# A change to a kernel

A Trainium2 kernel in Tile for eight cores. Each change is traced through the code before it is run; then its result is given, and at the end why.

## The reference

~~~python
import jax, jax.numpy as jnp
from jax import lax
import numpy as np
D_MODEL = 2048
BATCH = 1
SEQ = 512
DEPTH = 1
CHUNK = 64
FOX_HEADS = 8
FOX_HEAD_DIM = 128
FOX_WIDTH = FOX_HEADS * FOX_HEAD_DIM
Q_BLOCK = 128
FORGET_BIAS_INIT = 3.0
POOL_WINDOWS = (2, 4, 8, 16)
POOL_GROUPS = len(POOL_WINDOWS)
POOL_WIDTH = 1024
POOL_GROUP_DIM = POOL_WIDTH // POOL_GROUPS
N_BRANCHES = 2
IN_SPLITS = (
    FOX_WIDTH,
    2 * FOX_WIDTH,
    3 * FOX_WIDTH,
    3 * FOX_WIDTH + FOX_HEADS,
    3 * FOX_WIDTH + FOX_HEADS + POOL_WIDTH,
)
IN_COLS = 3 * FOX_WIDTH + FOX_HEADS + POOL_WIDTH + N_BRANCHES * D_MODEL
PEER_HEADS = 8
PEER_KEYS = 128
PEER_EXPERTS = PEER_KEYS * PEER_KEYS
PEER_QUERY_DIM = 256
PEER_HALF = PEER_QUERY_DIM // 2
PEER_TOPK = 16
PEER_TOKEN_BLOCK = 128
RMS_EPS = 1e-6
kernel_name = "hybrid_fox_pool_peer_block"
def rms_norm(x, g):
    xf = x.astype(jnp.float32)
    y = xf * lax.rsqrt(jnp.mean(xf * xf, axis=-1, keepdims=True) + RMS_EPS)
    return (y * g.astype(jnp.float32)).astype(x.dtype)
def forgetting_attention(q, k, v, log_f):
    seq = q.shape[2]
    c = jnp.cumsum(log_f, axis=-1)
    scale = FOX_HEAD_DIM ** -0.5
    outs = []
    for blk in range(seq // Q_BLOCK):
        q0 = blk * Q_BLOCK
        q1 = q0 + Q_BLOCK
        qb = q[:, :, q0:q1]
        kb = k[:, :, :q1]
        vb = v[:, :, :q1]
        logits = jnp.einsum('bhqd,bhkd->bhqk', qb, kb,
                            preferred_element_type=jnp.float32) * scale
        logits = logits + (c[:, :, q0:q1, None] - c[:, :, None, :q1])
        causal = jnp.arange(q0, q1)[:, None] >= jnp.arange(q1)[None, :]
        logits = jnp.where(causal, logits, -jnp.inf)
        p = jax.nn.softmax(logits, axis=-1)
        outs.append(jnp.einsum('bhqk,bhkd->bhqd', p.astype(v.dtype), vb))
    return jnp.concatenate(outs, axis=2)
def multiscale_pool(p, w_groups, scale):
    b, s, _ = p.shape
    pg = p.reshape(b, s, POOL_GROUPS, POOL_GROUP_DIM).astype(jnp.float32)
    csum = jnp.cumsum(pg, axis=1)
    pos = jnp.arange(s)
    outs = []
    for gi, w in enumerate(POOL_WINDOWS):
        cs = csum[:, :, gi]
        lagged = jnp.pad(cs, ((0, 0), (w, 0), (0, 0)))[:, :s]
        count = jnp.minimum(pos + 1, w).astype(jnp.float32)[None, :, None]
        outs.append((cs - lagged) / count - pg[:, :, gi])
    mixed = jnp.stack(outs, axis=2).astype(p.dtype)
    mixed = jnp.einsum('bsgc,gcd->bsgd', mixed, w_groups)
    return mixed.reshape(b, s, POOL_WIDTH) * scale
def peer(xn, w_query, sub_keys_1, sub_keys_2, expert_u, expert_v):
    b, s, d = xn.shape
    t = b * s
    xt = xn.reshape(t, d)
    q = (xt @ w_query).reshape(t, PEER_HEADS, PEER_QUERY_DIM).astype(jnp.float32)
    q1, q2 = q[..., :PEER_HALF], q[..., PEER_HALF:]
    s1 = jnp.einsum('thd,hkd->thk', q1, sub_keys_1.astype(jnp.float32))
    s2 = jnp.einsum('thd,hkd->thk', q2, sub_keys_2.astype(jnp.float32))
    v1, i1 = lax.top_k(s1, PEER_TOPK)
    v2, i2 = lax.top_k(s2, PEER_TOPK)
    cand = (v1[..., :, None] + v2[..., None, :]).reshape(t, PEER_HEADS, PEER_TOPK * PEER_TOPK)
    cand_idx = (i1[..., :, None] * PEER_KEYS + i2[..., None, :]).reshape(
        t, PEER_HEADS, PEER_TOPK * PEER_TOPK)
    top_s, top_pos = lax.top_k(cand, PEER_TOPK)
    expert_idx = jnp.take_along_axis(cand_idx, top_pos, axis=-1)
    gates = jax.nn.softmax(top_s, axis=-1).astype(xn.dtype)
    def token_block(args):
        xb, idx, g = args
        u = jnp.take(expert_u, idx, axis=0)
        a = jnp.einsum('thkd,td->thk', u, xb)
        hid = jax.nn.gelu(a) * g
        vsel = jnp.take(expert_v, idx, axis=0)
        return jnp.einsum('thk,thkd->td', hid, vsel)
    nb = t // PEER_TOKEN_BLOCK
    out = lax.map(token_block, (
        xt.reshape(nb, PEER_TOKEN_BLOCK, d),
        expert_idx.reshape(nb, PEER_TOKEN_BLOCK, PEER_HEADS, PEER_TOPK),
        gates.reshape(nb, PEER_TOKEN_BLOCK, PEER_HEADS, PEER_TOPK),
    ))
    return out.reshape(b, s, d)
def setup_float32(seed: int = 0) -> dict:
    key = jax.random.key(0)
    ks = jax.random.split(key, 20)
    f32 = jnp.float32
    def nrm(k, shape, std):
        return jax.random.normal(k, shape, f32) * std
    return {
        "x": nrm(ks[0], (BATCH, SEQ, D_MODEL), 1.0),
        "norm1_g": 1.0 + nrm(ks[1], (DEPTH, D_MODEL), 0.02),
        "w_in": nrm(ks[2], (DEPTH, D_MODEL, IN_COLS), D_MODEL ** -0.5),
        "forget_bias": FORGET_BIAS_INIT + nrm(ks[3], (DEPTH, FOX_HEADS), 0.5),
        "q_norm_g": 1.0 + nrm(ks[4], (DEPTH, FOX_HEAD_DIM), 0.02),
        "k_norm_g": 1.0 + nrm(ks[5], (DEPTH, FOX_HEAD_DIM), 0.02),
        "pool_group_w": nrm(ks[6], (DEPTH, POOL_GROUPS, POOL_GROUP_DIM, POOL_GROUP_DIM),
                            POOL_GROUP_DIM ** -0.5),
        "pool_scale": 1.0 + nrm(ks[7], (DEPTH, POOL_WIDTH), 0.02),
        "w_branch_attn": nrm(ks[8], (DEPTH, FOX_WIDTH, D_MODEL), FOX_WIDTH ** -0.5),
        "w_branch_pool": nrm(ks[9], (DEPTH, POOL_WIDTH, D_MODEL), POOL_WIDTH ** -0.5),
        "w_out": nrm(ks[10], (DEPTH, D_MODEL, D_MODEL), D_MODEL ** -0.5),
        "norm2_g": 1.0 + nrm(ks[11], (DEPTH, D_MODEL), 0.02),
        "peer_w_query": nrm(ks[12], (DEPTH, D_MODEL, PEER_HEADS * PEER_QUERY_DIM), D_MODEL ** -0.5),
        "peer_sub_keys_1": nrm(ks[13], (DEPTH, PEER_HEADS, PEER_KEYS, PEER_HALF), PEER_HALF ** -0.5),
        "peer_sub_keys_2": nrm(ks[14], (DEPTH, PEER_HEADS, PEER_KEYS, PEER_HALF), PEER_HALF ** -0.5),
        "peer_expert_u": nrm(ks[15], (DEPTH, PEER_EXPERTS, D_MODEL), D_MODEL ** -0.5),
        "peer_expert_v": nrm(ks[16], (DEPTH, PEER_EXPERTS, D_MODEL), PEER_HEADS ** -0.5),
    }
def reference_float32(x, norm1_g, w_in, forget_bias, q_norm_g, k_norm_g, pool_group_w, pool_scale,
              w_branch_attn, w_branch_pool, w_out, norm2_g, peer_w_query, peer_sub_keys_1,
              peer_sub_keys_2, peer_expert_u, peer_expert_v):
    b, s, _ = x.shape
    for l in range(DEPTH):
        h = rms_norm(x, norm1_g[l])
        proj = h @ w_in[l]
        q, k, v, fl, pin, gl = jnp.split(proj, IN_SPLITS, axis=-1)
        q = rms_norm(q.reshape(b, s, FOX_HEADS, FOX_HEAD_DIM), q_norm_g[l]).transpose(0, 2, 1, 3)
        k = rms_norm(k.reshape(b, s, FOX_HEADS, FOX_HEAD_DIM), k_norm_g[l]).transpose(0, 2, 1, 3)
        v = v.reshape(b, s, FOX_HEADS, FOX_HEAD_DIM).transpose(0, 2, 1, 3)
        log_f = jax.nn.log_sigmoid(fl.astype(jnp.float32)
                                   + forget_bias[l].astype(jnp.float32)).transpose(0, 2, 1)
        attn = forgetting_attention(q, k, v, log_f)
        y_attn = attn.transpose(0, 2, 1, 3).reshape(b, s, FOX_WIDTH) @ w_branch_attn[l]
        y_pool = multiscale_pool(pin, pool_group_w[l], pool_scale[l]) @ w_branch_pool[l]
        gates = jax.nn.sigmoid(gl.astype(jnp.float32)).astype(x.dtype).reshape(
            b, s, N_BRANCHES, D_MODEL)
        merged = gates[:, :, 0] * y_attn + gates[:, :, 1] * y_pool
        x = x + merged @ w_out[l]
        x = x + peer(rms_norm(x, norm2_g[l]), peer_w_query[l], peer_sub_keys_1[l],
                     peer_sub_keys_2[l], peer_expert_u[l], peer_expert_v[l])
    return x
_drawn_inputs = setup_float32
def setup_float32(seed=0):
    import zlib
    import numpy as np
    out = dict(_drawn_inputs(seed))
    spreads = {}
    factors = {'norm1_g': 2.707,
     'q_norm_g': 6.212,
     'k_norm_g': 5.889,
     'pool_scale': 9.072,
     'norm2_g': 8.0}
    for name, (base, spread) in spreads.items():
        noise = np.random.default_rng([zlib.crc32(name.encode()), seed]).standard_normal(out[name].shape)
        drawn = base * np.exp(spread * noise) if base else spread * noise
        out[name] = __import__('jax').numpy.asarray(drawn.astype(out[name].dtype))
    for name, factor in factors.items():
        out[name] = (out[name] * factor).astype(out[name].dtype)
    return out
def setup_inputs():
    return {k: jnp.asarray(v).astype(jnp.bfloat16) for k, v in setup_float32(0).items()}
def reference(**inputs):
    out = reference_float32(**{k: v.astype(jnp.float32) for k, v in inputs.items()})
    return jax.tree.map(lambda v: v.astype(jnp.bfloat16), out)
~~~

## The kernel

This version passes the check below. Parts that the changes do not touch are left out, as marked.

~~~python
import ml_dtypes
import numpy as np
import concourse.bass as bass
from concourse import mybir
BF = mybir.dt.bfloat16
F32 = mybir.dt.float32
I32 = mybir.dt.int32
U32 = mybir.dt.uint32
ACT = mybir.ActivationFunctionType
OP = mybir.AluOpType
AX = mybir.AxisListType.X
R8 = [list(range(8))]
C8 = ("core_a", "core_b", "hbm")
EPS = 1e-6
NT = 4
NSLOT = 25
RESERVE = 6
GPACE = 4
LPACE = 3
LAT = 0.2
WINDOWS = (2, 4, 8, 16)
PRIO = {
    "h": (3.269, 0.845, 3.291, 6.398),
    "forget": 1.472,
    "attn": (1.642, 2.567, 5.846, 3.079),
    "y": (2.457, 1.775, 4.556, 3.075),
    "o": (2.37, 2.616, 2.695, 6.408),
    "query": (2.109, 0.855, 2.663, 3.572),
    "norm": (5.097, 1.486, 3.074, 5.1),
    "x": 1.077,
    "out": 0.863,
    "e": (-0.141, 1.003, 3.069, 1.496),
    "p2": (5.1, 3.375, 5.12, 4.722),
    "mv": 6.225,
    "gather": 6.474,
    "prep": (0.863, 2.304, 2.643),
    "u": (2.36, 2.557, 6.772, 6.242, 4.123, 1.482, 2.912, 0.95),
    "p": (2.187, 2.686, 3.385, 3.821),
    "gates": (6.587, 8.684, 2.457, 9.675),
    "a": (8.657, 8.461, 8.101, 8.267),
}
VPRIO = {
    "chain": (-0.151, 0.873, 0.873, 1.632),
    "x": 8.943,
    "out": 2.515,
    "u": 8.481,
    "e": (1.462, 1.472, 1.482, 1.492),
    "p2": (1.297, 3.811, 1.123, 2.525),
    "prep": (5.413, 5.413, 5.413),
    "query": (4.113, 1.107, 8.613, 4.324),
    "norm": (2.879, 3.054, 5.865, 6.235),
    "p": (-0.151, -0.151, 7.802, -0.151),
    "gates": (2.119, 8.091, 7.811, 0.96),
}
ORDER = """
x0 cb x1 x2 wgt0 x3 wgt1 wbp wm0 wm1 wm2 wm4 wm6 wm5 cb2 cf
wgr wm3 wfl sk1 wo xo u0 sk0 wq u1 u2 u3 wba u4 u5 u6 u7
""".split()
def input_shard_spec():
    return {
        "w_branch_attn": (None, None, C8),
        "w_branch_pool": (None, None, C8),
        "w_out": (None, None, C8),
        "peer_w_query": (None, None, C8),
        "peer_sub_keys_1": (None, C8, None, None),
        "peer_sub_keys_2": (None, C8, None, None),
        "peer_expert_u": (None, C8, None),
        "forget_bias": (None, C8),
    }
def _consts():
    cb = np.zeros((128, 128 * 3 + 12 * 128 + 16 * 48 + 512), np.float32)
    q = np.arange(128)
    cb[:, 0:128] = np.eye(128)
    cb[:, 128:256] = np.where(q[None, :] <= q[:, None], 0.0, -1e30)
    cb[:, 256:384] = q[None, :]
    m = np.zeros((128, 3, 4, 128), np.float32)
    for g, w in enumerate(WINDOWS):
        for t in range(128):
            for tp in range(max(0, t - w + 1), t + 1):
                m[tp, 0, g, t] = 1.0 / min(t + 1, w)
                m[tp, 1, g, t] = 1.0 / w
            for tp in range(t - w + 1, 0):
                m[tp + 128, 2, g, t] = 1.0 / w
            m[t, 0, g, t] -= 1.0
            m[t, 1, g, t] -= 1.0
    cb[:, 384:1920] = m.reshape(128, -1)
    sel = np.zeros((16, 48), np.float32)
    sel[np.arange(16), np.arange(16) + 16] = 1.0
    cb[:, 1920:2688] = sel.reshape(1, -1)
    for r in range(12):
        cb[r, 2688 + 128 * (r // 3) : 2816 + 128 * (r // 3)] = 1.0
    cf = np.zeros((128, 168), np.float32)
    cf[:, 0:128] = (q[None, :] >= q[:, None]).astype(np.float32)
    cf[:, 128:144] = np.arange(16)[None, :]
    cf[:16, 144:160] = np.eye(16)
    cf[:, 160] = q
    bf = ml_dtypes.bfloat16
    return cb.astype(bf), cf
class Sched:
    def __init__(self):
        self.free = {}
        self.ev = {}
        self.res = {}
        self.thr = []
        self.lastx = 0.0
        self.n = 0
    def add(self, prio, gen, vprio=None):
        self.n += 1
        t = {"p": prio, "v": prio if vprio is None else vprio, "n": self.n, "g": gen, "r": 0.0, "q": None}
        self.thr.append(t)
        self._next(t, None)
    def _next(self, t, val):
        while True:
            try:
                t["q"] = t["g"].send(val)
            except StopIteration:
                self.thr.remove(t)
                return
            val = None
            k = t["q"][0]
            if k == "set":
                self.ev[t["q"][1]] = t["r"]
            elif k == "rel":
                self.res[t["q"][1]].append((t["r"], t["q"][2] if len(t["q"]) > 2 else 0))
            elif k == "prio":
                t["p"] = t["q"][1]
            else:
                return
    def run(self):
        while self.thr:
            moved = False
            for t in sorted(self.thr, key=lambda t: t["p"]):
                k = t["q"][0]
                if k == "w" and t["q"][1] in self.ev:
                    t["r"] = max(t["r"], self.ev[t["q"][1]])
                    self._next(t, None)
                    moved = True
                    break
                if k == "acq" and len(self.res[t["q"][1]]) > (t["q"][2]() if len(t["q"]) > 2 else 0):
                    pool = self.res[t["q"][1]]
                    tok = min(pool)
                    pool.remove(tok)
                    t["r"] = max(t["r"], tok[0])
                    self._next(t, tok[1])
                    moved = True
                    break
            if moved:
                continue
            best = None
            cand = []
            for t in self.thr:
                k, c = t["q"][0], t["q"][1]
                if k in ("w", "acq"):
                    continue
# ... lines 155 to 192 left out
def kernel(tc, ins, outs):
# ... lines 194 to 198 left out
    V = ins["peer_expert_v"][0]
    E = mybir.EngineType
    from contextlib import ExitStack
    es = ExitStack()
    with es:
        W = es.enter_context(tc.sbuf_pool(name="W", bufs=1))
        T = es.enter_context(tc.sbuf_pool(name="T", bufs=2))
        PS = es.enter_context(tc.psum_pool(name="PS", bufs=1))
        BIG = es.enter_context(tc.sbuf_pool(name="BIG", bufs=1))
        VB = es.enter_context(tc.sbuf_pool(name="VB", bufs=1))
        es.enter_context(tc.manual_schedule(engines={E.PE, E.DVE, E.Activation, E.Pool, E.SP}))
        sch = Sched()
        NB = {"g": 3, "t": 2, "a": 2, "po": 1}
        for k, n in NB.items():
            sch.res[k] = [(0.0, 0)] * n
        def ps(tag, shape, dt=F32, name=None):
            return PS.tile(shape, dt, tag=tag, name=name or tag, bufs=NB[tag])
        cb = W.tile([128, 3200], BF, name="cb")
        cf = W.tile([128, 168], F32, name="cf")
        d_cb = nc.inline_tensor(cb_np, name="cst_bf")
        d_cf = nc.inline_tensor(cf_np, name="cst_f")
        gr = W.tile([48, 128], BF, name="gr")
        wm = BIG.tile([128, 16, 512], BF, name="wm", offset=0)
        wgt = BIG.tile([128, 16, 2, 256], BF, name="wgt", offset=16384)
        hT = [BIG.tile([128, 16, 128], BF, name=f"hT{j}", offset=32768 + 4096 * j) for j in range(NT)]
        xts = [BIG.tile([128, 2048], BF, name=f"xt{j}", offset=49152 + 4096 * j) for j in range(NT)]
        wfl = W.tile([128, 16, 1], BF, name="wfl")
        fb = W.tile([128, 1], BF, name="fb")
        sk = W.tile([128, 2, 128], BF, name="sk")
        wgr = VB.tile([128, 8, 256], BF, name="wgr", offset=0)
        wbp = VB.tile([128, 8, 256], BF, name="wbp", offset=4096)
        xo = VB.tile([128, 4, 256], BF, name="xo", offset=8192)
        wgT = VB.tile([128, 8, 256], BF, name="wgT", offset=12288)
        wba = VB.tile([128, 8, 256], BF, name="wba", offset=32768)
        wp = VB.tile([128, 8, 256], BF, name="wp", offset=36864)
        wo = VB.tile([128, 16, 256], BF, name="wo", offset=40960)
        wq = VB.tile([128, 16, 256], BF, name="wq", offset=49152)
        xw = [W.tile([128, 16, 16], BF, name=f"xw{j}") for j in range(NT)]
        xz = W.tile([128, 16, 48], BF, name="xz")
        ones_bf = W.tile([128, 1], BF, name="ones_bf")
        ones_f = W.tile([128, 128], F32, name="ones_f")
        gT = W.tile([128, 44], F32, name="gT")
        xTo = W.tile([128, 4, 2, 128], BF, name="xTo")
        kyT = W.tile([128, 2, 128], BF, name="kyT")
        kT = W.tile([128, 512], BF, name="kT")
        vp = [W.tile([128, 256], BF, name=f"vp{j}") for j in range(NT)]
        ident = cb[:, 0:128]
        mask = cb[:, 128:256]
        iota128 = cb[:, 256:384]
        M = cb[:, 384:1920].rearrange("p (k g t) -> p k g t", k=3, g=4)
        sel48 = cb[:, 1920:2688].rearrange("p (t s) -> p t s", t=16)
        selc = cb[:12, 2688:3200].rearrange("r (b t) -> r b t", b=4)
        tri = cf[:, 0:128]
        iota16 = cf[:, 128:144]
        idf16 = cf[:16, 144:160]
        iota_p = cf[:, 160:161]
        crow = W.tile([12, 128], BF, name="crow")
        mhalf = W.tile([128, 1], F32, name="mhalf")
        niota = W.tile([128, 1], F32, name="niota")
        warm = W.tile([128, 1], F32, name="warm")
        loads = []
        def paced(lst, i, pace):
            if i >= pace:
                tc.add_manual_dep(
                    lst[i].ins,
                    lst[i - pace].ins.name,
                    mybir.DependencyInfo(mybir.DependencyClass.Sync, mybir.DependencyReason.DATA),
                    reason="pace",
                )
# ... lines 268 to 276 left out
        def ld_wm(i):
            return (f"wm{i}", 3.1, wm[:, :, 128 * i : 128 * i + 128], w_in[:, :, bass.ds(1024 * i + pid * 128, 128)])
        def ld_pool(g):
            return (
                f"wm{3 + g}",
                0.9,
                wm[:, :, 384 + 32 * g : 416 + 32 * g],
                w_in[:, :, bass.ds(3080 + 256 * g + pid * 32, 32)],
            )
        def ld_gate(s):
            return (f"wgt{s}", 3.2, wgt[:, :, s, :], w_in[:, :, bass.ds(4104 + 2048 * s + pid * 256, 256)])
        LD = [
            ("x0", 1.6, xts[0][:], ins["x"][0, 0:128, :]),
            ("cb", 0.4, cb[:, 0:384], d_cb[:, 0:384]),
            ("x1", 1.6, xts[1][:], ins["x"][0, 128:256, :]),
            ("wgr", 1.6, wgr[:], ins["pool_group_w"][0].rearrange("g (h p) d -> p (g h) d", p=128)),
            ("wbp", 1.6, wbp[:], ins["w_branch_pool"][0].rearrange("(a p) c -> p a c", p=128)),
            ("x2", 1.6, xts[2][:], ins["x"][0, 256:384, :]),
            ("x3", 1.6, xts[3][:], ins["x"][0, 384:512, :]),
            ld_gate(0),
            ld_gate(1),
            ("wfl", 0.9, wfl[:], w_in[:, :, bass.ds(3072 + pid, 1)]),
            ("cf", 0.4, cf[:], d_cf[:, :]),
        ]
        LD += [ld_wm(0), ld_wm(1), ld_wm(2)] + [ld_pool(g) for g in range(4)]
        LD += [
            ("cb2", 1.8, cb[:, 384:], d_cb[:, 384:]),
            ("wba", 1.6, wba[:], ins["w_branch_attn"][0].rearrange("(a p) c -> p a c", p=128)),
            ("wo", 3.2, wo[:], ins["w_out"][0].rearrange("(a p) c -> p a c", p=128)),
            ("xo", 0.8, xo[:], ins["x"][0].rearrange("(a p) d -> p a d", p=128)[:, :, bass.ds(pid * 256, 256)]),
            ("sk0", 0.3, sk[:, 0, :], ins["peer_sub_keys_1"][0, 0]),
            ("sk1", 0.3, sk[:, 1, :], ins["peer_sub_keys_2"][0, 0]),
            ("wq", 3.2, wq[:], ins["peer_w_query"][0].rearrange("(a p) c -> p a c", p=128)),
        ]
        LD = {one[0]: one for one in LD}
        names = []
        def load(name, cost, o, i):
            if len(names) >= LPACE:
                yield "w", names[-LPACE]
            yield "LD", cost, name
            names.append(name)
            loads.append(nc.sync.dma_start(out=o, in_=i))
            paced(loads, len(loads) - 1, LPACE)
        def th_load():
            for one in ORDER:
                if one in LD:
                    yield from load(*LD[one])
                else:
                    slot = yield "acq", "ur"
                    yield from load_u(int(one[1:]), slot)
        def rsqrt(dst, src, n, w):
            a = T.tile([128, w], F32, name=f"rsa{w}")
            h = T.tile([128, w], F32, name=f"rsh{w}")
            b = T.tile([128, w], I32, name=f"rsb{w}")
# ... lines 331 to 344 left out
        def exchange(dst, src, repeat=None, rearrange=None):
            with tc.collective(replica_groups=R8, shared_outs=[dst], sems=1) as cc:
                inc = cc.remote_dma_broadcast_einops(
                    dst, src, remote_sem=cc.sems[0], repeat=repeat, rearrange=rearrange
                )
                cc.wait_inc(cc.sems[0], inc, acquire=[dst])
        AG = "R p f -> S p R f"
# ... lines 352 to 357 left out
        def buf(slot, shape, name):
            return VB.tile(shape, BF, name=name, offset=4096 * slot)
        x2_open = [NT]
        def th_const():
# ... lines 362 to 367 left out
            nc.scalar.activation(warm[:], mhalf[:], ACT.Exp)
            yield "w", "cb"
            yield "acq", "t"
            yield "PE", 0.1
# ... lines 372 to 375 left out
            nc.vector.scalar_tensor_tensor(
                out=gT[:, 42:43], in0=gT[:, 40:41], scalar=128.0 ** -0.5, in1=gT[:, 41:42], op0=OP.mult, op1=OP.mult
            )
            yield "rel", "t"
            yield "set", "const"
        def th_h(j):
            xt = xts[j]
            yield "w", f"x{j}"
            yield "acq", "hh"
            slot = yield "acq", "v"
            yield "ACT", 1.9
            junk = buf(slot, [128, 2048], f"junk{j}")
            ss = T.tile([128, 1], F32, name="ss", bufs=4)
            nc.scalar.activation(junk[:], xt[:], ACT.Square, accum_out=ss[:])
            yield "rel", "v", slot
            yield "POOL", 0.7
            r1 = T.tile([128, 1], F32, name="r1", bufs=4)
            ra = T.tile([128, 1], F32, name="ra", bufs=4)
            nc.gpsimd.tensor_scalar(out=ra[:], in0=ss[:], scalar1=1.0 / 2048, scalar2=EPS, op0=OP.mult, op1=OP.add)
            nc.gpsimd.tensor_tensor(out=r1[:], in0=ra[:], in1=mhalf[:], op=OP.pow)
            yield "DVE", 0.7
            nc.vector.tensor_scalar(out=xt[:], in0=xt[:], scalar1=r1[:], scalar2=None, op0=OP.mult)
            yield "rel", "hh"
            yield "w", "const"
            for hf in range(2):
                hb = "tg"[hf]
                yield "acq", hb
                yield "PE", 0.7
                tp = ps(hb, [128, 8, 128], BF, name="h_tp")
                for i in range(8):
                    d0 = 128 * (8 * hf + i)
                    nc.tensor.transpose(tp[:, i, :], xt[:, d0 : d0 + 128], ident)
                if hf == 0 or j < 2:
                    yield "DVE", 1.2
                    nc.vector.tensor_tensor(
                        out=hT[j][:, 8 * hf : 8 * hf + 8, :],
                        in0=tp[:],
                        in1=gT[:, 8 * hf : 8 * hf + 8].unsqueeze(2).to_broadcast([128, 8, 128]),
                        op=OP.mult,
                    )
                else:
                    yield "ACT", 1.8
                    for i in range(8):
                        dt = 8 * hf + i
                        nc.scalar.activation(hT[j][:, dt, :], tp[:, i, :], ACT.Copy, scale=gT[:, dt : dt + 1])
                yield "rel", hb
            yield "set", f"h{j}"
        def th_forget():
            for j in range(NT):
                yield "w", f"h{j}"
            yield "w", "wfl"
            yield "w", "cf"
            yield "acq", "g"
            yield "PE", 1.7
            fp = ps("g", [128, 4], name="forget_fp")
            for j in range(NT):
                for dt in range(16):
                    nc.tensor.matmul(
                        fp[:, j : j + 1], lhsT=hT[j][:, dt, :], rhs=wfl[:, dt, :], start=(dt == 0), stop=(dt == 15)
                    )
            yield "DVE", 0.1
            xf = T.tile([128, 4], F32, name="xf", bufs=1)
            nc.vector.tensor_scalar(out=xf[:], in0=fp[:], scalar1=fb[:], scalar2=None, op0=OP.add)
            yield "rel", "g"
            yield "ACT", 3.0
            ab = T.tile([128, 4], F32, name="ab", bufs=1)
            nc.scalar.activation(ab[:], xf[:], ACT.Abs)
            nc.scalar.activation(ab[:], ab[:], ACT.Exp, scale=-1.0)
            nc.scalar.activation(ab[:], ab[:], ACT.Ln, bias=1.0)
            yield "DVE", 0.2
            sp = T.tile([128, 4], F32, name="sp", bufs=1)
            nc.vector.tensor_scalar(out=sp[:], in0=xf[:], scalar1=-1.0, scalar2=0.0, op0=OP.mult, op1=OP.max)
            nc.vector.tensor_tensor(out=sp[:], in0=sp[:], in1=ab[:], op=OP.add)
            yield "acq", "g"
            yield "PE", 0.8
            cp = ps("g", [128, 4], name="forget_cp")
            nc.tensor.matmul(cp[:], lhsT=tri, rhs=sp[:], start=True, stop=False)
            for i in range(3):
                nc.tensor.matmul(cp[:, i + 1 : 4], lhsT=ones_f[:], rhs=sp[:, 0 : 3 - i], start=False, stop=(i == 2))
            yield "DVE", 1.0
            parts = T.tile([128, 4, 3], BF, name="parts", bufs=1)
            rem = T.tile([128, 4], F32, name="rem", bufs=1)
            nc.vector.tensor_copy(parts[:, :, 0], cp[:])
            nc.vector.tensor_tensor(out=rem[:], in0=cp[:], in1=parts[:, :, 0], op=OP.subtract)
            nc.vector.tensor_copy(parts[:, :, 1], rem[:])
            nc.vector.tensor_tensor(out=rem[:], in0=rem[:], in1=parts[:, :, 1], op=OP.subtract)
            nc.vector.tensor_copy(parts[:, :, 2], rem[:])
            yield "rel", "g"
            yield "acq", "t"
            yield "PE", 0.1
            ct = ps("t", [12, 128], BF, name="forget_ct")
            nc.tensor.transpose(ct[:], parts[:].rearrange("p a b -> p (a b)"), ident)
            yield "DVE", 0.2
            nc.vector.tensor_copy(crow[:], ct[:])
            yield "rel", "t"
            yield "set", "crow"
        def th_prep_y():
            yield "w", "wgr"
            for g in range(4):
                yield "acq", "t"
                yield "PE", 0.3
                tp = ps("t", [128, 2, 256], BF, name="prep_y_tp")
                for dh in range(2):
                    for ch in range(2):
                        nc.tensor.transpose(
                            tp[:, dh, 128 * ch : 128 * ch + 128], wgr[:, 2 * g + ch, 128 * dh : 128 * dh + 128], ident
                        )
                yield "DVE", 0.7
                for dh in range(2):
                    nc.vector.tensor_scalar(
                        out=wgT[:, 2 * g + dh, :],
                        in0=tp[:, dh, :],
                        scalar1=gT[:, 32 + 2 * g + dh : 33 + 2 * g + dh],
                        scalar2=None,
                        op0=OP.mult,
                    )
                yield "rel", "t"
            yield "w", "wbp"
            for r2 in range(4):
                yield "acq", "g"
                yield "PE", 0.7
                pp = ps("g", [128, 2, 256], name="prep_y_pp")
                for rr in range(2):
                    r = 2 * r2 + rr
                    for dh in range(2):
                        for g in range(4):
                            nc.tensor.matmul(
                                pp[32 * g : 32 * g + 32, rr, :],
                                lhsT=wgT[:, 2 * g + dh, 32 * r : 32 * r + 32],
                                rhs=wbp[:, 2 * g + dh, :],
                                start=(dh == 0),
                                stop=(dh == 1),
                                tile_position=(0, 32 * g),
                            )
                yield "ACT", 0.5
                nc.scalar.copy(wp[:, 2 * r2 : 2 * r2 + 2, :], pp[:])
                yield "rel", "g"
            for i in (0, 1, 3):
                yield "rel", "v", i
            yield "set", "prep_y"
        def th_prep_o():
            yield "w", "xo"
            yield "acq", "t"
            yield "PE", 0.6
            tp = ps("t", [128, 4, 2, 128], BF, name="prep_o_tp")
            for j in range(NT):
                for ct in range(2):
                    nc.tensor.transpose(tp[:, j, ct, :], xo[:, j, 128 * ct : 128 * ct + 128], ident)
            yield "DVE", 1.1
            nc.vector.tensor_copy(xTo[:], tp[:])
            yield "rel", "t"
            yield "rel", "v", 2
            yield "set", "prep_o"
        def th_prep_q():
            yield "w", "sk1"
            yield "acq", "t"
            yield "PE", 0.2
            tp = ps("t", [128, 2, 128], BF, name="prep_q_tp")
            for i in range(2):
                nc.tensor.transpose(tp[:, i, :], sk[:, i, :], ident)
            yield "DVE", 0.4
            nc.vector.tensor_copy(kyT[:], tp[:])
            yield "rel", "t"
            yield "w", "wq"
            for dq in range(4):
                yield "DVE", 0.6
                for dt in range(4 * dq, 4 * dq + 4):
                    nc.vector.tensor_scalar(
                        out=wq[:, dt, :], in0=wq[:, dt, :], scalar1=gT[:, 16 + dt : 17 + dt], scalar2=None, op0=OP.mult
                    )
            yield "set", "prep_q"
        mps = {}
        th = {}
        def th_p(j):
            h = hT[j]
            yield "w", f"h{j}"
            yield "w", "wm0"
            yield "w", "wm1"
            yield "acq", "a"
            for d4 in range(0, 16, 8):
                yield "PE", 1.05
                if d4 == 0:
                    mps[j] = ps("a", [128, 256], name=f"stage_p_mp{j}")
                mp = mps[j]
                for dt in range(d4, d4 + 8):
                    nc.tensor.matmul(
                        mp[:], lhsT=h[:, dt, :], rhs=wm[:, dt, 0:256], start=(dt == 0), stop=(dt == 15)
                    )
            yield "set", f"pqk{j}"
            for i in range(2, 7):
                yield "w", f"wm{i}"
            yield "acq", "a"
            for d4 in range(0, 16, 8):
                yield "PE", 1.05
                if d4 == 0:
                    mv = ps("a", [128, 256], name=f"stage_p_mv{j}")
                for dt in range(d4, d4 + 8):
                    nc.tensor.matmul(
                        mv[:], lhsT=h[:, dt, :], rhs=wm[:, dt, 256:512], start=(dt == 0), stop=(dt == 15)
                    )
            yield "set", f"pm{j}"
            yield "ACT", 0.35
            nc.scalar.copy(vp[j][:], mv[:])
            yield "rel", "a"
            yield "set", f"vp{j}"
        def th_gates(j):
            h = hT[j]
            yield "w", f"h{j}"
            yield "w", "wgt0"
            if j:
                yield "w", f"gates{j - 1}"
            yield "acq", "g"
            for ct in range(4):
                yield "w", f"wgt{ct // 2}"
                yield "PE", 1.06
                if ct == 0:
                    gp_ = ps("g", [128, 4, 128], name=f"stage_gates{j}")
                for dt in range(16):
                    nc.tensor.matmul(
                        gp_[:, ct, :],
                        lhsT=wgt[:, dt, ct // 2, 128 * (ct % 2) : 128 * (ct % 2) + 128],
                        rhs=h[:, dt, :],
                        start=(dt == 0),
                        stop=(dt == 15),
                    )
            yield "acq", "th"
            yield "ACT", 0.5
            th[j] = T.tile([128, 512], BF, name="th", bufs=3)
            nc.scalar.activation(th[j][:], gp_[:].rearrange("p a b -> p (a b)"), ACT.Tanh, scale=0.5)
            yield "rel", "g"
            yield "set", f"gates{j}"
        x2T = {}
        cols = {}
        left = {"y": NT, "o": NT, "q": NT}
        def last(k):
            left[k] -= 1
            return left[k] == 0
        def th_chain(j):
            K = 128 * (j + 1)
            yield "w", f"pqk{j}"
            mp = mps[j]
            yield "acq", "qk"
            yield "ACT", 0.6
            s2 = T.tile([128, 2], F32, name="s2")
            jk = T.tile([128, 128], BF, name="jk", bufs=1)
            nc.scalar.activation(jk[:], mp[:, 0:128], ACT.Square, accum_out=s2[:, 0:1])
            nc.scalar.activation(jk[:], mp[:, 128:256], ACT.Square, accum_out=s2[:, 1:2])
            yield "DVE", 2.4
            rq = T.tile([128, 2], F32, name="rq")
            rsqrt(rq[:], s2[:], 128, 2)
            qk = T.tile([128, 2, 128], BF, name="qk")
            nc.vector.tensor_tensor(
# ... lines 628 to 639 left out
            qT = T.tile([128, 128], BF, name="qT", bufs=4)
# ... lines 641 to 646 left out
            yield "w", "crow"
            yield "w", "cb2"
            if j:
                yield "w", f"kT{j - 1}"
# ... lines 651 to 660 left out
            nm = T.tile([128, 1], F32, name="nm")
            nc.vector.reduce_max(nm[:], sp[:, :K], axis=AX, negate=True)
            yield "ACT", 0.2 + 0.1 * (j + 1)
            p = T.tile([128, 512], BF, name="p")
            sm = T.tile([128, 1], F32, name="sm")
# ... lines 666 to 668 left out
            rs = T.tile([128, 1], F32, name="rs")
# ... lines 670 to 677 left out
            pT = T.tile([128, 4, 128], BF, name="pT")
            nc.scalar.copy(pT[:, : j + 1, :], tp[:, : j + 1, :])
            yield "rel", "t"
            yield "w", "cb2"
            yield "w", f"vp{j}"
            if j:
# ... lines 684 to 702 left out
            pay = T.tile([128, 2, 128], BF, name="pay1", tag="pay", bufs=3)
# ... lines 704 to 710 left out
            yield "rel", "pay"
            yield "w", "wba"
            yield "w", "prep_y"
            yield "w", f"gates{j}"
            yield "prio", PRIO["y"][j]
            yield "acq", "y"
            yield "acq", "g"
            for s in range(2):
# ... lines 719 to 721 left out
                for ct in range(2):
                    for r in range(8):
                        nc.tensor.matmul(
                            yp[:, 2 * s + ct, :],
                            lhsT=(wba, wp)[s][:, r, 128 * ct : 128 * ct + 128],
                            rhs=rv[:, r, 128 * s : 128 * s + 128],
                            start=(r == 0),
# ... lines 729 to 733 left out
            t1 = T.tile([128, 512], BF, name="t1", bufs=1)
# ... lines 735 to 737 left out
            pay = T.tile([128, 256], BF, name="pay2", tag="pay", bufs=3)
# ... lines 739 to 749 left out
            yield "rel", "pay"
            yield "w", "wo"
            yield "w", "prep_o"
            yield "prio", PRIO["o"][j]
            yield "acq", "o"
            yield "acq", "g"
            for ct in range(2):
# ... lines 757 to 759 left out
                for dt in range(16):
                    nc.tensor.matmul(
                        xp[:, ct, :],
                        lhsT=wo[:, dt, 128 * ct : 128 * ct + 128],
                        rhs=rv2[:, dt // 2, 128 * (dt % 2) : 128 * (dt % 2) + 128],
                        start=(dt == 0),
# ... lines 766 to 770 left out
            pay = T.tile([128, 256], BF, name="pay3", tag="pay", bufs=3)
# ... lines 772 to 785 left out
            yield "X", 1.5
            x2 = buf(x2slot[j], [128, 8, 256], f"xx{j}")
            exchange(x2[:], pay[:], repeat=AG)
            yield "rel", "o"
            yield "rel", "pay"
            x2 = x2[:].rearrange("p r (c t) -> p (r c) t", c=2)
            x2T[j] = x2
            yield "set", f"x2{j}"
        x2slot = {}
        def th_x2free(j):
            for k in ("qb", "xw", "adone"):
                yield "w", f"{k}{j}"
            yield "rel", "v", x2slot[j]
        def th_query(j):
            yield "w", f"x2{j}"
            x2 = x2T[j]
            yield "w", "prep_q"
            yield "acq", "q"
            yield "acq", "g"
            for hf in range(2):
# ... lines 806 to 808 left out
                for dt in range(16):
                    nc.tensor.matmul(
                        qp[:, hf, :],
                        lhsT=wq[:, dt, 128 * hf : 128 * hf + 128],
                        rhs=x2[:, dt, :],
                        start=(dt == 0),
                        stop=(dt == 15),
# ... lines 816 to 820 left out
            qb = T.tile([128, 2, 128], BF, name="qb", bufs=1)
# ... lines 822 to 830 left out
            s = T.tile([128, 2, 128], F32, name="s", tag="tk", bufs=2)
            nc.scalar.copy(s[:], sps[:])
            yield "rel", "g"
            v = T.tile([128, 2, 16], F32, name="v")
            iu = T.tile([128, 2, 16], U32, name="iu")
            for hf in range(2):
                yield "DVE", 0.65
                if hf == 0:
                    s_ = T.tile([128, 2, 128], F32, name="s_", tag="tk", bufs=2)
# ... lines 840 to 848 left out
            fi = T.tile([128, 2, 16], F32, name="fi")
            nc.vector.tensor_copy(fi[:], iu[:])
            cand = T.tile([128, 16, 16], F32, name="cand", tag="tk", bufs=2)
# ... lines 852 to 859 left out
            ts = T.tile([128, 16], F32, name="ts")
            pu = T.tile([128, 16], U32, name="pu")
            cand2 = T.tile([128, 256], F32, name="cand2", tag="tk", bufs=2)
# ... lines 863 to 869 left out
            k12 = T.tile([128, 2, 16], U32, name="k12")
# ... lines 871 to 874 left out
            kf = T.tile([128, 2, 16], F32, name="kf")
            nc.vector.tensor_copy(kf[:], k12[:])
            eq = T.tile([128, 32, 16], BF, name="eq", tag="tk", bufs=2)
# ... lines 878 to 888 left out
            pay = T.tile([128, 4, 16], F32, name="payi")
# ... lines 890 to 893 left out
            nb = T.tile([128, 1], F32, name="nb")
# ... lines 895 to 898 left out
            ex = T.tile([128, 16], F32, name="ex")
            sm = T.tile([128, 1], F32, name="sm2")
            nc.scalar.activation(ex[:], ts[:], ACT.Exp, bias=nb[:], scale=rstd[:], accum_out=sm[:])
            yield "DVE", 0.3
            rs = T.tile([128, 1], F32, name="rs2")
# ... lines 904 to 907 left out
            rows = T.tile([16, 4, 8, 16], F32, name="rows", bufs=1)
# ... lines 909 to 915 left out
            c = T.tile([128, 4, 16], F32, name="cols", bufs=4)
            nc.vector.tensor_copy(c[:], tq[:])
            ei = T.tile([128, 16], I32, name="ei", bufs=4)
# ... lines 919 to 921 left out
            i2r = T.tile([16, 128], BF, name="i2r", bufs=4)
# ... lines 923 to 928 left out
        def th_norm2(j):
            yield "w", f"qb{j}"
            x2 = x2T[j]
            slot = yield "acq", "v"
            yield "ACT", 1.9
            sq = buf(slot, [128, 16, 128], f"sq{j}")
            nc.scalar.activation(sq[:], x2, ACT.Square)
            yield "acq", "g"
            yield "PE", 1.1
# ... lines 938 to 942 left out
            rstd = T.tile([128, 1], F32, name="rstd", bufs=4)
# ... lines 944 to 947 left out
            yield "DVE", 0.3
            nc.vector.tensor_copy(xw[j][:], x2[:, :, bass.ds(pid * 16, 16)])
            yield "set", f"xw{j}"
        vt = {}
        gath = []
        def th_gather():
            for n in range(16 * NT):
# ... lines 955 to 960 left out
                v = VB.tile([128, 2048], BF, name=f"v{n}", offset=4096 * slot)
# ... lines 962 to 971 left out
        U_OFF = [49152, 57344, 0, 8192, 32768, 40960, 16384, 24576]
        uT = {}
        ur = {}
        def load_u(ch, slot):
# ... lines 976 to 979 left out
            ur[ch] = (VB.tile([128, 16, 256], BF, name=f"ur{ch}", offset=16384 + 8192 * slot), slot)
# ... lines 981 to 987 left out
        def th_u():
            n = 0
            for ch in range(8):
# ... lines 991 to 997 left out
                else:
                    for j in range(NT):
                        yield "w", f"gates{j}"
                    yield "w", "crow"
                uT[ch] = None
# ... lines 1003 to 1008 left out
        def u_piece(ch, k, hf):
# ... lines 1010 to 1013 left out
            if uT[ch] is None:
                uT[ch] = BIG.tile([128, 2, 2048], BF, name=f"uT{ch}", offset=U_OFF[ch])
# ... lines 1016 to 1040 left out
        def th_a(j):
            yield "w", "U"
            yield "w", f"x2{j}"
            if j:
                yield "w", f"adone{j - 1}"
            x2 = x2T[j]
            slot = yield "acq", "v"
            asnd = buf(slot, [128, 8, 16, 16], f"asnd{j}")
            for gq in range(4):
                yield "acq", "a"
                for i in range(4):
# ... lines 1052 to 1055 left out
                    for dt in range(16):
                        nc.tensor.matmul(
                            ap_[:, i, :], lhsT=uT[dt // 2][:, dt % 2, e0 : e0 + 128], rhs=x2[:, dt, :],
                            start=(dt == 0), stop=(dt == 15),
                        )
# ... lines 1061 to 1083 left out
        def th_p2(j):
# ... lines 1085 to 1092 left out
            for tq in range(4):
# ... lines 1094 to 1102 left out
                if tq == 0:
                    p2s[j] = buf(p2slot[j], [128, 16, 128], f"p2{j}")
                p2 = p2s[j][:, 4 * tq : 4 * tq + 4, :]
                nc.scalar.activation(p2, bp[:], ACT.Abs, bias=niota[:])
                nc.scalar.activation(p2, p2, ACT.Relu, bias=1.0, scale=-1.0)
                yield "rel", "g"
            yield "acq", "H"
            yield "DVE", 0.9
            Hs[j] = T.tile([128, 16, 48], BF, name="H")
            nc.vector.tensor_tensor(
                out=Hs[j][:], in0=sel48, in1=cols[j][0][:, 2, :].unsqueeze(2).to_broadcast([128, 16, 48]), op=OP.mult
            )
            yield "set", f"p2{j}"
        def th_e(j):
            yield "w", f"ar{j}"
            yield "w", f"p2{j}"
            c, ei, i2r = cols[j]
            p2 = p2s[j]
            ar = arv[j][:].rearrange("p r (i t) -> p (r i) t", t=16)
            yield "acq", "e"
            asel = T.tile([128, 16], F32, name="asel")
            for tq in range(4):
                sch.add(PRIO["e"][j] + 0.01 * tq, e_piece(j, tq, asel, p2, ar, c), VPRIO["e"][j] + 0.01 * tq)
            for tq in range(4):
                yield "w", f"H{j}{tq}"
# ... lines 1128 to 1131 left out
        def e_piece(j, tq, asel, p2, ar, c):
# ... lines 1133 to 1135 left out
            for k in range(4):
                nc.tensor.matmul(ep[:, k, :], lhsT=p2[:, 4 * tq + k, :], rhs=ar[:, :, 4 * tq + k], start=True, stop=True)
            yield "DVE", 1.9
            q = slice(4 * tq, 4 * tq + 4)
            for k in range(4):
                t = 4 * tq + k
                jk = T.tile([128, 128], BF, name="jk2", bufs=1)
# ... lines 1143 to 1146 left out
            a = T.tile([128, 4], F32, name="ga", bufs=4)
# ... lines 1148 to 1195 left out
        def out_part(j, po):
            sch.thr[-1]["r"] = sch.free["PE"] + LAT
            yield "ACT", 0.4
            ob = T.tile([128, 256], BF, name="ob", tag="t1", bufs=1)
# ... lines 1200 to 1219 left out
        for j in range(NT):
            sch.add(PRIO["h"][j], th_h(j))
            sch.add(PRIO["p"][j], th_p(j), VPRIO["p"][j])
            sch.add(PRIO["gates"][j], th_gates(j), VPRIO["gates"][j])
            sch.add(PRIO["attn"][j], th_chain(j), VPRIO["chain"][j])
            sch.add(PRIO["query"][j], th_query(j), VPRIO["query"][j])
            sch.add(PRIO["norm"][j], th_norm2(j), VPRIO["norm"][j])
            sch.add(0, th_x2free(j))
            sch.add(PRIO["a"][j], th_a(j))
            sch.add(PRIO["e"][j], th_e(j))
            sch.add(PRIO["p2"][j], th_p2(j), VPRIO["p2"][j])
        sch.add(PRIO["forget"], th_forget())
        sch.add(PRIO["prep"][0], th_prep_y(), VPRIO["prep"][0])
        sch.add(PRIO["prep"][1], th_prep_o(), VPRIO["prep"][1])
        sch.add(PRIO["prep"][2], th_prep_q(), VPRIO["prep"][2])
        sch.add(PRIO["gather"], th_gather())
        sch.add(PRIO["mv"], th_mv())
        sch.add(PRIO["u"][0], th_u())
        sch.run()
~~~

## The check

Each version is built for the chip and then run in the instruction-level simulator with its race detector on. The run must end, and the outputs must be finite and agree with the reference within bounds. A version can fail by a data race, a semaphore race, a deadlock, NaN or inf, wrong values, a read of memory that it has not written, or a refusal by the build. The simulator fills memory that was never written with NaN and refuses most reads of bytes that still belong to an earlier tile. Tile gives a tile its slot at its first write; tiles of one tag take their slots in the order in which the code first writes them, while other ready work may be reordered; a deadlock over slots is found when the kernel is built.

## Change 1, to the kernel above

~~~diff
--- before.py
+++ after.py
@@ -20,41 +20,41 @@
 LAT = 0.2
 WINDOWS = (2, 4, 8, 16)
 PRIO = {
-    "h": (3.269, 0.845, 3.291, 6.398),
-    "forget": 1.472,
-    "attn": (1.642, 2.567, 5.846, 3.079),
-    "y": (2.457, 1.775, 4.556, 3.075),
-    "o": (2.37, 2.616, 2.695, 6.408),
-    "query": (2.109, 0.855, 2.663, 3.572),
-    "norm": (5.097, 1.486, 3.074, 5.1),
-    "x": 1.077,
-    "out": 0.863,
-    "e": (-0.141, 1.003, 3.069, 1.496),
-    "p2": (5.1, 3.375, 5.12, 4.722),
-    "mv": 6.225,
-    "gather": 6.474,
-    "prep": (0.863, 2.304, 2.643),
-    "u": (2.36, 2.557, 6.772, 6.242, 4.123, 1.482, 2.912, 0.95),
-    "p": (2.187, 2.686, 3.385, 3.821),
-    "gates": (6.587, 8.684, 2.457, 9.675),
-    "a": (8.657, 8.461, 8.101, 8.267),
+    "h": (5.734, 5.049, 7.099, 2.476),
+    "forget": -0.269,
+    "attn": (-1.636, 2.595, 5.306, 7.271),
+    "y": (7.865, 7.166, 7.383, 8.512),
+    "o": (5.055, 3.76, 5.945, 2.593),
+    "query": (2.224, 2.307, 2.297, 2.84),
+    "norm": (1.519, 1.529, 1.539, 1.549),
+    "x": 6.059,
+    "out": 2.301,
+    "e": (0.547, 5.459, 5.469, 5.479),
+    "p2": (7.176, 7.84, 2.559, 1.529),
+    "mv": 4.89,
+    "gather": 3.383,
+    "prep": (2.233, 1.227, 2.641),
+    "u": (2.632, 0.755, 4.111, 4.15, 2.98, 3.721, 1.539, 5.045),
+    "p": (0.756, 2.045, 2.301, 2.569),
+    "gates": (7.186, 2.022, 2.032, 1.663),
+    "a": (7.82, 8.818, 8.224, 7.82),
 }
 VPRIO = {
-    "chain": (-0.151, 0.873, 0.873, 1.632),
-    "x": 8.943,
-    "out": 2.515,
-    "u": 8.481,
-    "e": (1.462, 1.472, 1.482, 1.492),
-    "p2": (1.297, 3.811, 1.123, 2.525),
-    "prep": (5.413, 5.413, 5.413),
-    "query": (4.113, 1.107, 8.613, 4.324),
-    "norm": (2.879, 3.054, 5.865, 6.235),
-    "p": (-0.151, -0.151, 7.802, -0.151),
-    "gates": (2.119, 8.091, 7.811, 0.96),
+    "chain": (-1.606, 7.432, 0.557, 1.644),
+    "x": 7.176,
+    "out": 2.012,
+    "u": 5.582,
+    "e": (1.929, 1.929, 1.929, 1.686),
+    "p2": (5.449, 5.459, 6.046, 1.452),
+    "prep": (3.283, 2.651, -1.636),
+    "query": (7.385, -1.144, 7.061, 2.291),
+    "norm": (5.592, -1.427, 9.061, 2.579),
+    "p": (0.765, 1.559, 0.501, 0.765),
+    "gates": (0.4, 1.519, 1.519, 1.519),
 }
 ORDER = """
-x0 cb x1 x2 wgt0 x3 wgt1 wbp wm0 wm1 wm2 wm4 wm6 wm5 cb2 cf
-wgr wm3 wfl sk1 wo xo u0 sk0 wq u1 u2 u3 wba u4 u5 u6 u7
+x0 wgr cb x3 wbp sk1 x2 wgt0 x1 wgt1 wfl wm0 wm6 cf wba wm1
+wm3 sk0 wm5 wm2 wm4 cb2 xo u0 wo u1 wq u2 u3 u4 u5 u6 u7
 """.split()
 def input_shard_spec():
     return {
@@ -470,6 +470,7 @@
             yield "rel", "t"
             yield "set", "crow"
         def th_prep_y():
+            yield "w", "const"
             yield "w", "wgr"
             for g in range(4):
                 yield "acq", "t"
@@ -514,6 +515,7 @@
                 yield "rel", "v", i
             yield "set", "prep_y"
         def th_prep_o():
+            yield "w", "const"
             yield "w", "xo"
             yield "acq", "t"
             yield "PE", 0.6
@@ -527,6 +529,8 @@
             yield "rel", "v", 2
             yield "set", "prep_o"
         def th_prep_q():
+            yield "w", "const"
+            yield "w", "sk0"
             yield "w", "sk1"
             yield "acq", "t"
             yield "PE", 0.2
~~~

### Trace

1. The diff, hunk by hunk:
   - `PRIO`: new floats for every key. The tuple lengths are unchanged: 4 for the per-j keys, 3 for `prep`, 8 for `u`. The emission order can move, and with it the slot tokens that the threads get.
   - `VPRIO`: likewise, with lengths kept (`chain`, `e`, `p2`, `query`, `norm`, `p`, `gates` 4, `prep` 3).
   - `ORDER`: a permutation of the load names. It touches the destinations in W, BIG and VB and the `ur` tokens.
   - `th_prep_y`: new wait on `const`, before its reads of `ident` and `gT[:, 32:40]`.
   - `th_prep_o`: new wait on `const`, before its read of `ident`.
   - `th_prep_q`: new waits on `const` and `sk0`, before its reads of `ident`, `sk[:, 0, :]` and `gT[:, 16:32]`.

2. Is every load still issued exactly once? The new list has x0, x1, x2, x3; wgr, wbp, wba, wo, wq, xo; cb, cb2, cf; wgt0, wgt1; wfl; wm0 through wm6 (in the order 0, 6, 1, 3, 5, 2, 4); sk0, sk1; u0 through u7. `LD` has 11 entries, plus 7, plus 7, which is 25. The list holds those 25 and eight u names, 33 in all. The old list has the same 33. No event name is lost, and no unknown name reaches `int(one[1:])`.

3. Does the load pacing cycle? Each load waits on `names[-LPACE]`, a load issued three earlier by the same thread, and `paced` adds a dependency on the same earlier DMA. These edges point backward in emission order for any permutation, so they close. The dependencies are per DMA and do not rely on completion order on the queue, which the Trainium skill's DMA page says does not exist.

4. Can a load block on `ur` while holding back something that would free it? The `ur` tiles sit at 16384 + 8192·slot in VB, and `wba` starts at 32768, so two buffers fit below it. New order: u0, wo, u1, wq, u2. Suppose only one token existed. u1 would then wait for u0 to be consumed. `U_OFF[0]` = 49152 is the xt0 and xt1 region, which needs the h stages; these need x and `const`, loaded earlier. Neither wo nor wq appears in that path as printed. The old order put wba after u3, so u0 to u3 had to be obtainable before any y stage could run. In the new order wo sits behind one u and wq behind two, and wba precedes them all. The direction is easier than before. The bodies of `load_u`, `th_u` and `u_piece` are left out.

5. Do the later chunks still find their BIG regions free? u2 and u3 go to 0 and 8192 (wm), u4 and u5 to 32768 and 40960 (hT), u6 and u7 to 16384 and 24576 (wgt). The printed branch waits on all four `gates{j}` and on `crow`. `crow` is set after the forget matmuls that read hT. All of those waits are events rather than priorities. The gates need wgt0 and wgt1, which precede u0; forget needs wfl and cf, also before u0. No loop. The remaining branch of `th_u` is left out.

6. wgr now loads second, before cb. Would `th_prep_y` transpose with an `ident` not yet loaded, or multiply by an unwritten `gT`? Previously that was only kept off by timing. Now `yield "w", "const"` stands first, `th_const` waits on `cb` before its PE work, and it sets `const` after its last printed `gT` write. Both writers are emitted before the reads, and Tile then adds the semaphores. Closed.

7. `th_prep_o` reads `ident` and `xo`. Waits on `const` and `xo` precede the transposes. `xTo` goes out under `prep_o`, for which the o stage waits. Closed.

8. sk1 now loads sixth and sk0 about eighteenth. The loop transposes `sk[:, i, :]` for i = 0 and 1. With only the `sk1` wait, i = 0 could have read bytes with no earlier writer in program order. `yield "w", "sk0"` shuts this. `wq` is then awaited before the scaling by `gT[:, 16 + dt : 17 + dt]`. Closed.

9. Do the new waits hold a token while waiting? All stand before the first `acq` of `t`. None of the three threads owns a PSUM buffer then. `th_const` itself needs only `cb` and one `t` in the printed part, and nobody waits for `const` while holding `t`: `th_h` waits for it after `rel hh` and before `acq` of `t`. No cycle.

10. Other reads that a changed load order could expose: `th_p` waits wm0 and wm1, then wm2 to wm6 before columns 256 to 511. `th_gates` waits wgt0, then `wgt{ct // 2}` before each ct. The forget stage waits on all h, wfl and cf. The chain waits on crow and cb2 before the printed use points, then wba, prep_y, wo and prep_o. The query follows x2, hence cb2, crow and cf. Every load's printed consumer has an event of its own or an inherited one.

11. Can new priorities deadlock the PSUM tokens? `th_p` may hold one of the two `a` buffers and ask for another. If p0 and p1 hold both, their pqk events are already set, and the chain's squares need no second `a`. mps is read ahead of the `vp` wait. `th_gates` holds one `g` while it waits for `th`; gates j waits on `gates{j-1}`, so at most one of three `g` is tied up, and the y stages use the other two.

12. y1 (7.166) now outranks y0 (7.865), with three `th` buffers. Could gates3 reuse a buffer still to be read? It acquires a `th` token only after some y stage frees one, and Tile hands it a slot from the free pool. The old numbers also ranked y1 ahead of y0. The `left` counter counts stages rather than assuming j = 3 is last. No fault appears.

13. p2 priorities now favour j = 3 and 2 over 0 and 1 (1.529, 2.559 against 7.176, 7.84), and `H` is a token taken at the end of `th_p2`. If j = 2 and 3 took both `H` buffers first while the mv stage needs j = 0, a circle would be conceivable. Queries reach p2 one x2 at a time, and `th_a` orders itself by `adone{j-1}`. The head of `th_p2`, the release of `H`, and `th_mv` are left out, so nothing printed confirms that circle; the old numbers were out of order too (3.375 for j = 1 ahead of 5.1 for j = 0).

14. Weighing: no tile shape, size or dtype changes, and the slots that set the VB offsets are the same set, so space and operand legality stand. The riskiest new access is the prep transposes and scalings under the reordered loads, closed by the added `const` and `sk0` waits. What remains is a possible token deadlock from the new priorities in left-out lines, which no printed line shows. The forecast is a pass.

Verdict before the run: it passes the check (chance of passing: 82 in 100).

### Result

The version passed the check.

## Why change 1 passed

A near version produced NaN or inf:

~~~text
concourse.bass_interp.WorkerFailure: Worker process crashed during simulation: 1 (exit code 1), 2 (exit code 1), 3 (exit code 1), 4 (exit code 1), 5 (exit code 1), 6 (exit code 1), 7 (exit code 1), 8 (exit code 1)
Worker 1 raised bass_rust.NonfiniteError: prep_q_tp_217 has 16384 nan elements, 50%
(The other workers' errors are in this exception's `raised`, and on stderr.)
~~~

From that version to this one:

~~~diff
--- before.py
+++ after.py
@@ -471,4 +471,5 @@
             yield "set", "crow"
         def th_prep_y():
+            yield "w", "const"
             yield "w", "wgr"
             for g in range(4):
@@ -515,4 +516,5 @@
             yield "set", "prep_y"
         def th_prep_o():
+            yield "w", "const"
             yield "w", "xo"
             yield "acq", "t"
@@ -528,4 +530,6 @@
             yield "set", "prep_o"
         def th_prep_q():
+            yield "w", "const"
+            yield "w", "sk0"
             yield "w", "sk1"
             yield "acq", "t"
~~~

The risky spot is `th_prep_q`. The new `ORDER` loads `sk1` sixth and `sk0` eighteenth, while the thread transposes `sk[:, i, :]` for both values of i into one `prep_q_tp`. With `yield "w", "sk1"` alone, the transpose could be emitted before the DMA that fills `sk[:, 0, :]`. It would then have no earlier writer to depend on, and Tile would add no wait. The added `yield "w", "sk0"` puts that DMA first in the code.

The near version shows the fault: `prep_q_tp_217 has 16384 nan elements, 50%`. The tile is [128, 2, 128], 32768 elements, so exactly one of its two transposes is NaN. `ident` is not the cause: one thread issues `cb` third and `sk1` sixth, so the wait for `sk1` already put the DMA that fills `ident` first. The message does not name `sk`, but `sk1` was awaited too, so the NaN half is i = 0, which reads `sk[:, 0, :]`. The rule comes from the check: memory that was never written holds NaN.

The kernel before the change had the same lone `sk1` wait, with `sk1` twentieth and `sk0` twenty-fourth. Only the emission order that its priorities produced can have protected it there; no event did. The near version lacked the three `const` waits too, but its message is not about them; what they do alone is not run.

On a chip. No chip run of this version is shown, and a pass in the simulator leaves that open.

The trace in hindsight. Step 8 decided it: it set sixth against eighteenth and named `yield "w", "sk0"` as the line that closes i = 0.

Step 4 is false in part: "The direction is easier than before". That holds for `wba`, which had four u loads ahead of it and now has none. `wo` went from none to one and `wq` from one to two.

Step 6 is false in part as well: "Previously that was only kept off by timing". For `ident` the old `ORDER` did it, since one thread loaded `cb` second and `wgr` seventeenth; only the write of `gT` had nothing in `th_prep_y` that waited for it.

Steps 4, 5 and 13 rested partly on left-out lines (`load_u`, `th_u`, `u_piece`, `th_p2`, `th_mv`). In step 13, "Queries reach p2 one x2 at a time" is a guess. The pass settles their open doubt: these priorities reach no token deadlock when the kernel is built, and the run ends.

To carry over. When a change reorders loads or scheduler priorities, check that each thread waits, by an event of its own or an inherited one, for every buffer it reads.
